# A change to a kernel

A Trainium2 kernel in raw Bass. Each change is traced through the code before it is run; then its result is given, and at the end why.

## The inputs

From the reference program:

~~~python
D_MODEL = 2048
BATCH = 1
SEQ = 256
DEPTH = 2
D_MIX = D_MODEL
HEAD_DIM = 128
N_HEADS_A = 8
N_HEADS_B = 8
D_A = N_HEADS_A * HEAD_DIM
D_B = N_HEADS_B * HEAD_DIM
IDX_HEADS = 16
IDX_DIM = 64
TOPK_MAX = 256
Q_BLOCK = 128
RET_CHUNK = 128
N_BUCKETS = 32
MAX_EXACT = 16
MAX_DISTANCE = 128
ROPE_BASE = 10000.0
EPS = 1e-6
IN_SIZES = (D_A, HEAD_DIM, HEAD_DIM, D_A, IDX_HEADS * IDX_DIM, IDX_DIM, IDX_HEADS, D_B, D_B, D_B, D_B)
N_IN = 2 * D_A + 2 * HEAD_DIM + IDX_HEADS * IDX_DIM + IDX_DIM + IDX_HEADS + 4 * D_B
DEPTH_2 = 1
CHUNK = 64
N_META = 16
SB_HEADS = 8
FOX_HEADS = 8
SB_WIDTH = SB_HEADS * HEAD_DIM
FOX_WIDTH = FOX_HEADS * HEAD_DIM
MIX_WIDTH = SB_WIDTH + FOX_WIDTH
C_IN = 3 * SB_WIDTH + 4 * FOX_WIDTH + FOX_HEADS
PEER_HEADS = 8
PEER_TOPK = 16
N_KEYS = 128
N_EXPERTS = N_KEYS * N_KEYS
D_KEY = 256
PEER_BLOCK = 128
_drawn_inputs = setup_inputs
def setup_inputs(seed=0):
    out = dict(first_inputs(seed))
    for name, value in second_inputs(seed + 1).items():
        if name != "x":
            out[name + "_2"] = value
    return out
def setup_inputs(seed=0):
    import zlib
    import numpy as np
    out = dict(_drawn_inputs(seed))
    spreads = {}
    factors = {'q_norm_gain': 6.737,
     'k_norm_gain': 6.798,
     'ret_norm_gain': 2.79,
     'fox_q_gain_2': 4.65,
     'fox_k_gain_2': 4.994,
     'sb_out_gain_2': 8.072,
     'fox_out_gain_2': 13.626,
     'norm_ffn_2': 7.933}
    for name, (base, spread) in spreads.items():
        noise = np.random.default_rng([zlib.crc32(name.encode()), seed]).standard_normal(out[name].shape)
        drawn = base * np.exp(spread * noise) if base else spread * noise
        out[name] = __import__('jax').numpy.asarray(drawn.astype(out[name].dtype))
    for name, factor in factors.items():
        out[name] = (out[name] * factor).astype(out[name].dtype)
    return out
~~~

## The kernel

This version passes the check below. Parts that the changes do not touch are left out, as marked.

~~~python
from contextlib import ExitStack
import numpy as np
import concourse.bass as bass
from concourse import mybir
# ... lines 5 to 10 stand in the diff
D = 2048
NK = 16
EPS = 1e-6
NEGV = -1.0e30
# ... lines 15 to 23 stand in the diff
         ("fox_q_gain_2", 1), ("fox_k_gain_2", 1), ("ret_norm_gain", 16), ("sb_out_gain_2", 8),
         ("fox_out_gain_2", 8)]
def constants():
    i = np.arange(128)
# ... lines 28 to 50 left out
class Lane:
    def __init__(self, sem):
        self.sem, self.n, self.q, self.seen = sem, 0, [], {}
    def now(self):
        return (self.sem, self.n)
    def wait(self, *marks):
        for m in marks:
# ... lines 58 to 60 left out
            self.q.append(lambda e, m=m: e.wait_ge(m[0], m[1]))
    def do(self, fn, *marks):
        self.wait(*marks)
        self.n += 1
        self.q.append(lambda e, fn=fn: fn(e).then_inc(self.sem, 1))
        return self.now()
    def then(self, fn, *marks):
        return self.do(fn, *marks, self.now())
    def plain(self, fn, *marks):
        self.wait(*marks)
        self.q.append(fn)
    def dma(self, sem, cnt, fn, *marks):
        self.wait(*marks)
        cnt[0] += 16
        self.q.append(lambda e, fn=fn: fn(e).then_inc(sem, 16))
        return (sem, cnt[0])
def mixer_peer_program(nc, I, out):
    with ExitStack() as ctx:
        def sb(name, shape, dt=F32):
            return ctx.enter_context(nc.sbuf_tensor(name, shape, dt))
# ... lines 81 to 91 stand in the diff
        SY = sb("SY", [128, 2560])
        CW = sb("CW", [128, NCW])
        cols = sb("cols", [128, 102])
        bcol = sb("bcol", [128, 96])
        cact = sb("cact", [128, 16])
        cs = sb("cs", [128, 2, 2, 64])
# ... lines 98 to 107 stand in the diff
        fcol = sb("fcol", [128, 2, 8])
        ident = CW[:, ID:ID + 128]
        ones = CW[:, ONE:ONE + 128]
        pp = [ctx.enter_context(nc.psum_tensor(f"pp{i}", [128, 512], F32)) for i in range(4)]
        side_bank, side_free = pp[3], [None]
        tp = [ctx.enter_context(nc.psum_tensor(f"tp{i}", [128, 1024], F32)) for i in range(2)]
        pp_free = [None] * 3
        tp_free = [[], []]
        tpn = [0]
        def pair():
            i = tpn[0] % 2
            tpn[0] += 1
            T.wait(*tp_free[i])
            return tp[i], i
        r_sem = [sem(f"s_r{i}") for i in range(NS)]
        r_cnt = [[0] for _ in range(NS)]
        r_free = [[] for _ in range(NS)]
        rn = [0]
        s_c, s_cn = sem("s_c"), [0]
        s_d, s_dn = [sem("s_d0"), sem("s_d1")], [[0], [0]]
        s_m, s_mn = [sem(f"s_m{j}") for j in range(3)], [[0], [0], [0]]
        s_o, s_on = sem("s_o"), [0]
        def load(src, shape):
            i = rn[0] % NS
            rn[0] += 1
            a, b = shape
            v = ring[:, i, 0:a * b].rearrange("p (a b) -> p a b", a=a)
            m = S_.dma(r_sem[i], r_cnt[i], lambda e: e.dma_start(v, src), *r_free[i])
            return v, m, i
        def mm(o, l, r, start, stop, *marks, skip=False, last=False):
            f = lambda e: e.matmul(o, l, r, start=start, stop=stop, skip_group_check=skip)
            if last:
                return T.do(f, *marks)
            T.plain(f, *marks)
        def tr(o, i, *marks, last=False, k=128):
            f = lambda e: e.transpose(o, i, ident[0:k, 0:k])
            if last:
                return T.do(f, *marks)
            T.plain(f, *marks)
        todo, other, side = [], [], []
# ... lines 148 to 155 left out
        def pump(rates):
            for k, q in ((0, todo), (1, other), (2, side)):
                owed[k] += rates[k]
                while owed[k] >= 1:
                    step(q)
                    owed[k] -= 1
# ... lines 162 to 164 left out
        def act(o, i, f, *marks, **kw):
            return A.then(lambda e: e.activation(o, i, f, **kw), *marks)
        def tt(o, a, b, op, *marks):
            return V.then(lambda e: e.tensor_tensor(o, a, b, op), *marks)
        def ts(o, a, s1, s2, op0, op1, *marks):
            if s2 is None:
                return V.then(lambda e: e.tensor_scalar(o, a, s1, None, op0), *marks)
            return V.then(lambda e: e.tensor_scalar(o, a, s1, s2, op0, op1), *marks)
# ... lines 173 to 176 left out
        def vcopy(o, i, *marks):
            return V.then(lambda e: e.tensor_copy(o, i), *marks)
# ... lines 179 to 189 left out
        A.dma(s_c, s_cn, lambda e: e.dma_start(CW[:, :], I["cw"]))
        stk = S[:, 0:128]
        stk2 = S[:, 128:256]
        r0 = 0
        for nm, nr in ROWS1:
            ap = I[nm]
            src = (ap if len(ap.shape) == 2 else ap.rearrange("(a n) -> a n", a=1)).rearrange("a (k p) -> (a k) p", p=128)
# ... lines 197 to 211 stand in the diff
            A.dma(s_c, s_cn, lambda e, q=q: e.dma_start(
                rb[32 * q:32 * q + 32, 8 * q:8 * q + 8], I["rel_bias"]), mz)
            A.dma(s_c, s_cn, lambda e, q=q: e.dma_start(
                rb0[32 * q + 1:32 * q + 32, 8 * q:8 * q + 8], I["rel_bias"][0:31, :]))
        c_in = A.dma(s_c, s_cn, lambda e: e.dma_start(x[:, :, :], x_d))
        pr, i = pair()
        tr(pr[:, 0:102], stk[0:102, :], c_in, k=102)
# ... lines 219 to 221 left out
        tp_free[i] = [c_col]
# ... lines 223 to 225 left out
            o += nr
        def col(nm, k=0, n=1):
            return cols[:, off[nm] + k:off[nm] + k + n]
        m = act(cact[:, :], col("c", 0, 16), ACT.Exp, c_col, scale=-1.0)
# ... lines 230 to 242 stand in the diff
            C1 = 6.28125
            C2 = float(np.float32(TP - C1))
            C2 = float(np.float32(np.round(C2 * 2 ** 21) / 2 ** 21))
            C3 = float(TP - C1 - C2)
            a2 = ang.rearrange("p (t n) -> p t n", t=2)
            for t in range(2):
                ts(a2[:, t, :], CW[:, INV:INV + 64], pf[:, t:t + 1], None, ALU.mult, None)
            for w in (1, 0):
                ts(kf, ang, 1.0 / TP, 0.25 * (1 - w), ALU.mult, ALU.add)
                vcopy(ki, kf)
                vcopy(kf, ki)
                r = cs[:, w, :, :].rearrange("p t n -> p (t n)")
                stt(r, kf, -C1, ang, ALU.mult, ALU.add)
                stt(r, kf, -C2, r, ALU.mult, ALU.add)
                stt(r, kf, -C3, r, ALU.mult, ALU.add)
                if w == 0:
# ... lines 259 to 265 stand in the diff
            for t in range(2):
                hit = TAB[:, 0:4096]
                for half in range(2):
                    hv = hit.rearrange("p (i q) -> p i q", q=128)
                    tt(hv, pk[:, t * 128:(t + 1) * 128].unsqueeze(1).to_broadcast([128, 32, 128]),
                       psf[:, half * 32:(half + 1) * 32].unsqueeze(2).to_broadcast([128, 32, 128]), ALU.subtract,
                       T.now())
                    mh = ts(hit, hit, CW[:, CUT:CUT + 1], None, ALU.is_ge, None)
# ... lines 274 to 278 left out
                    for q in range(2 if t == 0 else 4):
                        o, n = (0, 128) if t == 0 else (1024, 256)
                        uv = U[:, o:o + 8 * n].rearrange("p (h n) -> p h n", h=8)
                        k0 = 64 * q + 32 * half
# ... lines 283 to 287 left out
        def mod_done(l, g0, g1):
            mc = mcol[:, l, 4 * g0:4 * g1]
            tt(mc, mrow[:, 4 * g0:4 * g1], bcol[:, l * 48 + 4 * g0:l * 48 + 4 * g1], ALU.add)
            if g1 == 8:
                sc_ = mcol[:, l, 16:32]
                ts(sc_, sc_, 1.0, None, ALU.add, None)
                tt(sc_, sc_, col("norm_gain", 16 * l, 16), ALU.mult)
# ... lines 295 to 309 stand in the diff
            pr, i = pair()
            for b in range(4):
                m = mm(pr[:, b:b + 1], msum[:, b * 128:(b + 1) * 128], CW[:, ROW:ROW + 1], True, True, mc, last=(b == 3))
            msum_pe[0] = m
            tp_free[i] = [vcopy(mrow[:, 4 * g:4 * g + 4], pr[:, 0:4], m)]
        def mods(l, g0, g1):
            for g in range(g0, g1):
                yield from mod_group(l, g)
            mod_done(l, g0, g1)
        class Room:
            def __init__(self, s, small, half):
# ... lines 321 to 327 stand in the diff
        def row_norm(meta, squared=True):
            A.wait(V.now(), T.now())
            if not squared:
                for t in range(2):
# ... lines 332 to 335 left out
            if meta:
                act(P[0:16, 1, D:2 * D], P[0:16, 0, D:2 * D], ACT.Square, s_meta, accum_out=ss[0:16, 2:3])
                rstd(q1[0:16, 2:3], ss[0:16, 2:3], D, q2[0:16, 2:3], q3[0:16, 2:3], A.now())
            m = rstd(q1[:, 0:2], ss[:, 0:2], D, q2[:, 0:2], q3[:, 0:2], A.now())
            for t in range(2):
                m2 = act(P[:, t, 0:D], x[:, t, :], ACT.Copy, m, scale=q1[:, t:t + 1])
# ... lines 342 to 386 stand in the diff
            pr, i = pair()
            m = msum_pe[0] = mm(pr[0:16, 0:n], CW[:, SEL:SEL + 16], msum[:, 0:n], True, True, mc, last=True)
            tp_free[i] = [act(dst, pr[0:16, 0:n], ACT.Copy, m)]
            evac[0] = A.now()
        evac = [None]
        def head_rms(R, v, nh, p, *marks):
            f = v.rearrange("p (h d) -> p h d", h=nh)
            sq = R.S[0:p, 0:nh * 128].rearrange("p (h d) -> p h d", h=nh)
            tt(sq, f, f, ALU.mult, R.pe, R.act, *marks)
            red(R.ss[0:p, 0:nh], sq, ALU.add)
            rstd(R.q1[0:p, 0:nh], R.ss[0:p, 0:nh], 128, R.q2[0:p, 0:nh], R.q3[0:p, 0:nh])
            return tt(f, f, R.q1[0:p, 0:nh].unsqueeze(2).to_broadcast([p, nh, 128]), ALU.mult)
        def gate(g0, y0):
            for t in range(2):
# ... lines 401 to 409 stand in the diff
        def turn_heads(R, src, dst, nh, ready, **kw):
            for h0 in range(0, nh, 4):
                n = min(4, nh - h0)
                pr, i = pair()
# ... lines 414 to 421 left out
        def sparse(l, ready):
# ... lines 423 to 425 left out
            for t in range(2):
                ki = P[:, t, KI:KI + 64]
# ... lines 428 to 430 left out
            for e_ in range(2):
                for t in range(2):
                    o = e_ * 256 + t * 128
                    mt = tr(pr[:, o:o + 128], S[:, t * 256 + e_ * 128:t * 256 + e_ * 128 + 128], m,
                            last=(e_ == 1 and t == 1))
            mki = vcopy(KIT[:, :, :].rearrange("p a n -> p (a n)"), pr[:, 0:512], mt)
            tp_free[i] = [mki]
# ... lines 438 to 443 stand in the diff
                used = [V.now(), V.now()]
                for g in range(4):
                    pr, i = pair()
                    for b in range(2):
                        for e_ in range(2):
                            m = mm(pr[:, b * 512 + e_ * nk:b * 512 + (e_ + 1) * nk],
                                   TA[:, 2 * g + b, t * 128:(t + 1) * 128], KIT[:, e_, 0:nk], True, True,
                                   mq, mki, last=(b == 1 and e_ == 1))
# ... lines 452 to 474 left out
            for t in range(2):
                head_rms(R, P[:, t, QA:QA + 1024], 8, 128, ready[5])
                mk = head_rms(R, P[:, t, KA:KA + 128], 1, 128)
# ... lines 478 to 486 left out
            for t in range(2):
                nk = 128 * (t + 1)
                for g in range(2):
                    pr, i = pair()
                    for h in range(4):
                        o = (h // 2) * 512 + (h % 2) * nk
                        m = mm(pr[:, o:o + nk], TA[:, 4 * g + h, t * 128:(t + 1) * 128], KAT[:, 0:nk], True, True,
                               mq, last=(h == 3))
# ... lines 495 to 512 left out
                    for h in range(4):
                        for kt in range(nt):
                            o = (h * nt + kt) * 128
                            m = tr(pr[:, o:o + 128], s4[:, h, kt * 128:(kt + 1) * 128], me,
                                   last=(h == 3 and kt == nt - 1))
# ... lines 518 to 535 left out
        def retention(half, ready):
            R, S = RY, RY.S
# ... lines 538 to 554 left out
            for g in (2 * half, 2 * half + 1):
                if g % 2 == 0:
# ... lines 557 to 559 left out
                    for mq in turn_heads(R, lambda t, h: P[:, t, KB + (h0 + h) * 128:KB + (h0 + h + 1) * 128], TK, 4, mr,
                                         scale=SC):
# ... lines 562 to 564 left out
                md = G.dma(s_d[b], s_dn[b], lambda e, g=g, dmt=dmt: e.dma_start(
                    dmt, I["dm"][:, 2 * g:2 * g + 2, :].rearrange("p h n -> p (h n)")), dm_free[b])
                pr, i = pair()
                for h in range(2):
                    hh = 2 * (g % 2) + h
                    mm(pr[:, h * 512:h * 512 + 256], TK[:, hh, 0:128], TQ[:, hh, :], True, True, mq)
                    m = mm(pr[:, h * 512 + 256:h * 512 + 384], TK[:, hh, 128:256], TQ[:, hh, 128:256], True, True,
                           last=True)
# ... lines 573 to 579 left out
                for h in range(2):
# ... lines 581 to 583 left out
                    m = mm(pr[:, 512 + h * 128:640 + h * 128], st[:, h, 256:384], P[:, 1, vb:vb + 128], False, True,
                           last=True)
# ... lines 586 to 590 left out
            for t in range(2):
                c0 = QB + 512 * half
# ... lines 593 to 599 left out
        def cgroups(*spans):
            r = []
            for c0, n, w in spans:
                r += [(c0 + j * w, w) for j in range(n)]
            return r
        def square(n, t, m):
            act(SY[:, t * 512:t * 512 + 512], x[:, t, n * 512:(n + 1) * 512], ACT.Square, m, RY.pe,
# ... lines 607 to 614 stand in the diff
            pass
        todo.append(tables())
        side += [mods(0, 8, 12), mods(1, 0, 8), mods(1, 8, 12)]
# ... lines 618 to 625 stand in the diff
            def after(n):
                ready[n] = A.now()
                if n == 3:
                    todo.append(sparse(l, ready))
                if n == 8:
                    other.append(retention(0, ready))
                if n == 11:
                    other.append(retention(1, ready))
# ... lines 634 to 643 stand in the diff
            if l == 0:
# ... lines 645 to 654 stand in the diff
            for k0 in range(0, NK, 8):
                for k in range(k0, k0 + 8):
                    md = ts(S[:, (k - k0) * 128:(k - k0 + 1) * 128], ident, mcol[:, l, 32 + k:33 + k], None, ALU.mult,
                            None, T.now(), A.now())
                pr, i = pair()
# ... lines 660 to 683 stand in the diff
        A.wait(T.now(), V.now())
        def meta(c0, w):
            for a, b in ((SK, MSK), (SV, MSV), (FK, MFK), (FV, MFV)):
                if a <= c0 < a + 1024:
                    return 0, PM[:, b + c0 - a:b + c0 - a + w]
            if c0 + w > FL:
                return FL - c0, PM[:, MFL:MFL + 8]
            return None
        def turn_keys(R, src, msrc, TB, ready, **kw):
# ... lines 693 to 697 left out
            mk = act(TB[:, :, 0:16], pr[:, 0:64].rearrange("p (h n) -> p h n", h=4), ACT.Copy, m, **kw)
            tp_free[i] = [mk]
            yield mk
        def stick(half, ready):
            R, S = RY, RY.S
            TA = R.H[:, 0:1024].rearrange("p (h n) -> p h n", h=4)
            TB = R.H[:, 1024:2112].rearrange("p (h n) -> p h n", h=4)
# ... lines 705 to 709 left out
            for g in (2 * half, 2 * half + 1):
                if g % 2 == 0:
                    h0 = 2 * g
                    for _ in turn_heads(R, lambda t, h: P[:, t, SQ + (h0 + h) * 128:SQ + (h0 + h + 1) * 128], TA, 4, ready):
                        yield
                    for mk in turn_keys(R, lambda t, h: P[:, t, SK + (h0 + h) * 128:SK + (h0 + h + 1) * 128],
                                        lambda h: PM[:, MSK + (h0 + h) * 128:MSK + (h0 + h + 1) * 128], TB, ready):
                        yield
                pr, i = pair()
                for h in range(2):
                    hh = 2 * (g % 2) + h
                    mm(pr[:, h * 512:h * 512 + 256], TB[:, hh, 16:144], TA[:, hh, :], True, True, mk)
                    m = mm(pr[:, h * 512 + 256:h * 512 + 384], TB[:, hh, 144:272], TA[:, hh, 128:256], True, True,
                           last=True)
                tp_free[i] = [ts(zx, pr.rearrange("p (h n) -> p h n", h=2)[:, :, 0:384], SC, None, ALU.mult, None,
                                 m, R.pe, R.act)]
                pr, i = pair()
                for h in range(2):
                    m = mm(pr[0:16, h * 256:(h + 1) * 256], TB[:, 2 * (g % 2) + h, 0:16], TA[:, 2 * (g % 2) + h, :], True, True,
                           last=True)
                tp_free[i] = [ts(zm, pr[0:16, 0:512].rearrange("p (h n) -> p h n", h=2), SC, None, ALU.mult, None, m)]
                mz = V.now()
# ... lines 732 to 791 left out
        def fox(half, ready):
            R, S, mx, rs, q1 = RX, RX.S, RX.mx, RX.rs, RX.q1
            TA = R.H[:, 0:1024].rearrange("p (h n) -> p h n", h=4)
            TB = R.H[:, 1024:2112].rearrange("p (h n) -> p h n", h=4)
            tru = CW[:, TRU:TRU + 128]
# ... lines 797 to 803 stand in the diff
                    act(e1, e1, ACT.Exp, scale=-1.0)
                    m = act(e1, e1, ACT.Ln, bias=1.0)
                    stt(f, f, 0.0, e1, ALU.min, ALU.subtract, m)
                mf = V.now()
                pr, i = pair()
# ... lines 809 to 825 left out
            for g in (2 * half, 2 * half + 1):
                if g % 2 == 0:
                    h0 = 2 * g
                    for _ in turn_heads(R, lambda t, h: P[:, t, FQ + (h0 + h) * 128:FQ + (h0 + h + 1) * 128], TA, 4, mr,
                                        scale=gq):
# ... lines 831 to 840 left out
                for t in range(2):
# ... lines 842 to 885 left out
                    for h in range(2):
# ... lines 887 to 889 left out
                        for kt in range(1, nt):
                            m = mm(pr[:, o:o + 128], pT[:, h, kt * 128:(kt + 1) * 128],
                                   P[:, kt - 1, FV + hv:FV + hv + 128], False, kt == nt - 1, last=True)
                    R.pe = m
                    tp_free[i] = [tt(P[:, t, FQ + g * 256:FQ + (g + 1) * 256].rearrange("p (h d) -> p h d", h=2),
                                     pr[:, 0:256].rearrange("p (h d) -> p h d", h=2),
                                     rs[:, 0:2].unsqueeze(2).to_broadcast([128, 2, 128]), ALU.mult, m)]
# ... lines 897 to 912 stand in the diff
            if n in (3, 9):
                other.append(stick(n // 9, A.now()))
# ... lines 915 to 967 stand in the diff
        tf = hx[:, 2560:2816].rearrange("p (b k) -> p b k", b=16)
        bv = hx[:, 2816:2944].rearrange("p (h k) -> p h k", h=8)
        bj = hx[:, 2944:3072].bitcast(U32)
        bh = hx[:, 3072:3200].bitcast(U32)
        fa = hx[:, 3200:3328]
        fi = [hx[:, 3328:3456], hx[:, 3456:3584]]
# ... lines 974 to 978 left out
        V.wait(T.now(), A.now())
# ... lines 980 to 992 left out
        def choose(t, h0):
# ... lines 994 to 1023 left out
            stt(fa[:, j2], fi[0][:, j2], 128.0, fi[1][:, j2], ALU.mult, ALU.add)
            mi[t, h0] = vcopy(ix[:, t, j2], fa[:, j2])
            c3 = co[:, t, :].rearrange("p (h k) -> p h k", h=8)[:, h2, :]
            m = tt(c3, bv[:, h2, :], bv[:, h2, 0:1].to_broadcast([128, 2, 16]), ALU.subtract)
            m = act(c3, c3, ACT.Exp, m)
            red(ss[:, 0:2], c3, ALU.add, m)
# ... lines 1030 to 1045 stand in the diff
            for j in range(j0, j0 + 32):
                u, m, i = gather(I["peer_u_2"], t, j, mi[t, j0 // 16])
                g_free[i] = V.then(lambda e, u=u, j=j: e.tensor_tensor_reduce(
                    out=u, in0=u, in1=hn[t], scale=1.0, scalar=0.0, op0=ALU.mult, op1=ALU.add,
# ... lines 1050 to 1058 left out
        G.wait(T.now(), V.now(), A.now())
        scores(0)
        todo.append(choose(0, 0))
        drain(todo)
        for t in range(2):
            for h0 in range(0, 8, 2):
# ... lines 1065 to 1070 stand in the diff
        for t in range(2):
            m = act(aa[:, t, :], aa[:, t, :], ACT.Gelu, V.now())
            tt(co[:, t, :], co[:, t, :], aa[:, t, :], ALU.mult, m)
        o_d = out.rearrange("a (t p) d -> (a p) t d", p=128)
# ... lines 1075 to 1104 left out
~~~

## The check

Each version is built for the chip and then run in the instruction-level simulator with its race detector on. The run must end, and the outputs must be finite and agree with the reference within bounds. A version can fail by a data race, a semaphore race, a deadlock, NaN or inf, wrong values, a read of memory that it has not written, or a refusal by the build. The simulator fills memory that was never written with NaN and refuses most reads of bytes that still belong to an earlier tile.

## Change 1, to the kernel above

~~~diff
--- before.py
+++ after.py
@@ -5,6 +5,7 @@
 ALU = mybir.AluOpType
 ACT = mybir.ActivationFunctionType
 F32 = mybir.dt.float32
+FR = mybir.dt.float32r
 I32 = mybir.dt.int32
 U32 = mybir.dt.uint32
 AX = mybir.AxisListType.X
@@ -15,9 +16,9 @@
 TAKEN = -3.0e38
 SC = 128.0 ** -0.5
 QA, KA, VA, GA, QI, KI, WI, QB, KB, VB, GB = (0, 1024, 1152, 1280, 2304, 3328, 3392, 3408, 4432, 5456, 6480)
-NIN = 7504
+GBP, FHP = (QI, 6144)
+NP = 6496
 SQ, SK, SV, FQ, FK, FV, FG, FL = (0, 1024, 2048, 3072, 4096, 5120, 6144, 7168)
-CIN = 7176
 MSK, MSV, MFK, MFV, MFL = (0, 1024, 2048, 3072, 4096)
 ID, ONE, TRL, TRU, NTT, SM, NSM, INV, CUT, SEL, ROW, NCW = (0, 128, 256, 384, 512, 640, 768, 896, 976, 980, 996, 1000)
 ROWS1 = [("c", 16), ("norm_gain", 32), ("norm_mix_2", 16), ("q_norm_gain", 2), ("k_norm_gain", 2),
@@ -81,11 +82,15 @@
         def sem(name):
             return ctx.enter_context(nc.semaphore(name))
         V, A, T, G, S_ = (Lane(sem("l_" + n)) for n in ("v", "a", "t", "g", "s"))
-        NS = 5
+        NS, NB = 5, 2
         x = sb("x", [128, 2, D])
-        hT = sb("hT", [128, NK, 272])
-        P = sb("P", [128, 2, NIN])
-        ring = sb("ring", [128, NS, 2048])
+        hH = sb("hH", [128, NK, 256], FR)
+        hL = sb("hL", [128, NK, 256], FR)
+        hM = sb("hM", [128, NK, 32])
+        P = sb("P", [128, 2, NP])
+        ring = sb("ring", [128, NS, 1024])
+        wH = [sb(f"wH{j}", [128, 1024], FR) for j in range(NB)]
+        wL = [sb(f"wL{j}", [128, 1024], FR) for j in range(NB)]
         U = sb("U", [128, 4608])
         TAB = sb("TAB", [128, 4224])
         S = sb("S", [128, 2560])
@@ -98,10 +103,9 @@
         mcol = sb("mcol", [128, 2, 48])
         mrow = sb("mrow", [128, 48])
         msum = sb("msum", [128, 512])
-        KIT = sb("KIT", [128, 2, 256])
-        KAT = sb("KAT", [128, 256])
-        IW = sb("IW", [128, 256])
-        NEG = sb("NEG", [128, 384])
+        MI = sb("MI", [128, 1408])
+        KIT = MI[:, 0:512].rearrange("p (a n) -> p a n", a=2)
+        KAT, IW, NEG = MI[:, 512:768], MI[:, 768:1024], MI[:, 1024:1408]
         sm = sb("sm", [128, 160])
         smy = sb("smy", [128, 120])
         lf = sb("lf", [128, 3, 8])
@@ -197,15 +201,15 @@
             A.dma(s_c, s_cn, lambda e, r=r0, n=nr, s=src: e.dma_start(stk[r:r + n, :], s))
             r0 += nr
         A.dma(s_c, s_cn, lambda e: e.dma_start(stk2[0:96, :], I["b_mod"].rearrange("a (k p) -> (a k) p", p=128)))
-        posr = S[:, 256:512].bitcast(I32)
-        posc = S[:, 512:514].bitcast(I32)
-        poss = S[:, 516:580].bitcast(I32)
-        rb, rb0 = S[:, 584:616], S[:, 616:648]
+        posr = S[:, 1256:1512].bitcast(I32)
+        posc = S[:, 1512:1514].bitcast(I32)
+        poss = S[:, 1516:1580].bitcast(I32)
+        rb, rb0 = S[:, 1584:1616], S[:, 1616:1648]
         A.dma(s_c, s_cn, lambda e: e.dma_start(posr, I["positions"][0, :].partition_broadcast(128)))
         for t in range(2):
             A.dma(s_c, s_cn, lambda e, t=t: e.dma_start(
                 posc[:, t:t + 1], I["positions"][0, t * 128:(t + 1) * 128].rearrange("(p a) -> p a", a=1)))
-        mz = V.then(lambda e: e.memset(S[:, 584:648], 0.0))
+        mz = V.then(lambda e: e.memset(S[:, 1584:1648], 0.0))
         for q in range(4):
             A.dma(s_c, s_cn, lambda e, q=q: e.dma_start(
                 poss[32 * q:32 * q + 32, :], I["positions"][0, 64 * q:64 * q + 64].partition_broadcast(32)))
@@ -230,13 +234,13 @@
         ts(cact[:, :], cact[:, :], 1.0, None, ALU.add, None, m)
         recip(cact[:, :], cact[:, :])
         c_act = tt(cact[:, :], cact[:, :], col("c", 0, 16), ALU.mult)
-        cs_done = [None]
+        cs_done, qi_read = [None], [None]
         def tables():
-            pf = S[:, 648:650]
-            pk = S[:, 652:908]
-            ang = S[:, 908:1036]
-            kf = S[:, 1036:1164]
-            ki = S[:, 1164:1292].bitcast(I32)
+            pf = S[:, 1648:1650]
+            pk = S[:, 1652:1908]
+            ang = S[:, 1908:2036]
+            kf = S[:, 2036:2164]
+            ki = S[:, 2164:2292].bitcast(I32)
             vcopy(pf, posc, c_in)
             vcopy(pk, posr)
             TP = 6.283185307179586
@@ -259,7 +263,7 @@
                     ts(r, r, 0.5 * np.pi, None, ALU.add, None)
                 m = ts(r, r, 3.1415925, -3.1415925, ALU.min, ALU.max)
                 cs_done[0] = act(r, r, ACT.Sin, m)
-            psf = S[:, 1292:1356]
+            psf = S[:, 2292:2356]
             vcopy(psf, poss)
             tt(rb, rb, rb0, ALU.subtract)
             yield
@@ -295,15 +299,16 @@
             mod_ready[l, g1] = V.now()
         msum_pe = [None]
         def mod_group(l, g):
-            for pc in range(4):
-                w, m, i = load(I["w_mod"][l, pc * 512:(pc + 1) * 512, g * 512:(g + 1) * 512]
-                               .rearrange("(k p) n -> p k n", p=128), (4, 512))
-                for k in range(4):
-                    kk = 4 * pc + k
-                    fin = mm(side_bank[32 * k:32 * k + 32, :], cact[:, kk:kk + 1].to_broadcast([128, 32]), w[:, k, :],
-                             pc == 0, pc == 3, m, c_act, side_free[0] if pc == 0 else None, last=(k == 3))
+            for pc in range(8):
+                w, m, i = load(I["w_mod"][l, pc * 256:(pc + 1) * 256, g * 512:(g + 1) * 512]
+                               .rearrange("(k p) n -> p k n", p=128), (2, 512))
+                for k in range(2):
+                    kk = 2 * pc + k
+                    q = 32 * (kk % 4)
+                    fin = mm(side_bank[q:q + 32, :], cact[:, kk:kk + 1].to_broadcast([128, 32]), w[:, k, :],
+                             kk < 4, kk >= 12, m, c_act, side_free[0] if pc == 0 else None, last=(k == 1))
                 r_free[i] = [fin]
-                if pc < 3:
+                if pc < 7:
                     yield
             mc = side_free[0] = act(msum[:, :], side_bank[:, :], ACT.Copy, fin, msum_pe[0])
             yield
@@ -321,7 +326,7 @@
                 self.S, self.H = s, half
                 self.ss, self.q1, self.q2, self.q3 = (small[:, 24 * j:24 * j + 24] for j in range(4))
                 self.mx, self.rs, self.m8 = small[:, 96:104], small[:, 104:112], small[:, 112:120]
-                self.pe = self.act = None
+                self.pe = self.act = self.vec = None
         RX = Room(S, sm, TAB[:, 0:2112])
         RY = Room(SY, smy, TAB[:, 2112:4224])
         ss, q1, q2, q3 = RX.ss, RX.q1, RX.q2, RX.q3
@@ -342,45 +347,70 @@
             if meta:
                 m2 = act(P[0:16, 1, D:2 * D], P[0:16, 0, D:2 * D], ACT.Copy, scale=q1[0:16, 2:3])
             return m2
-        def to_hT(src, ready, ev, extra=()):
+        def to_h(src, ready, ev):
             for k0 in range(0, NK, 4):
+                R = (RX, RY)[k0 // 4 % 2]
+                tmp = R.S[:, 0:1024]
                 pr, i = pair()
                 for k in range(k0, k0 + 4):
                     for t in range(2):
                         o = (k - k0) * 256 + t * 128
                         m = tr(pr[:, o:o + 128], src(t, k), ready, last=(k == k0 + 3 and t == 1))
-                fr = []
                 for k in range(k0, k0 + 4):
-                    fr.append(ev(k, hT[:, k, 0:256], pr[:, (k - k0) * 256:(k - k0 + 1) * 256], m))
-                tp_free[i] = fr
-            return fr
+                    e = ev(k, tmp[:, (k - k0) * 256:(k - k0 + 1) * 256], pr[:, (k - k0) * 256:(k - k0 + 1) * 256], m,
+                           R.pe, R.act, R.vec)
+                tp_free[i] = [e]
+                th = tmp.rearrange("p (k n) -> p k n", k=4)
+                mh = A.then(lambda e_, k0=k0, th=th: e_.activation(hH[:, k0:k0 + 4, :], th, ACT.Copy), e)
+                ml = V.do(lambda e_, k0=k0, th=th: e_.tensor_tensor(hL[:, k0:k0 + 4, :], th, hH[:, k0:k0 + 4, :].bitcast(F32),
+                                                               ALU.subtract), mh)
+                R.act, R.vec = mh, ml
+            return ml
+        w_n = [0]
+        w_free = [None] * NB
+        def split(wd, c0, w, pc):
+            raw, m, i = load(wd[pc * 256:(pc + 1) * 256, c0:c0 + w].rearrange("(k p) n -> p k n", p=128), (2, w))
+            j = w_n[0] % NB
+            w_n[0] += 1
+            hi, lo = (b[j][:, 0:2 * w].rearrange("p (k n) -> p k n", k=2) for b in (wH, wL))
+            mh = A.do(lambda e: e.activation(hi, raw, ACT.Copy), m, w_free[j])
+            ml = V.do(lambda e: e.tensor_tensor(lo, raw, hi.bitcast(F32), ALU.subtract), mh, w_free[j])
+            r_free[i] = [ml]
+            return raw, hi, lo, m, ml, i, j
+        def three(o, l, r, first, final, *marks, skip=False, last=False):
+            mm(o, l[0], r[0], first, False, *marks, skip=skip)
+            mm(o, l[0], r[1], False, False, skip=skip)
+            return mm(o, l[1], r[0], False, final, skip=skip, last=last)
         def project(wd, groups, ready, store, after=None, meta=None, rates=lambda n: (1, 1, 1)):
-            for n, (c0, w) in enumerate(groups):
+            pieces = [(n, c0, w, pc) for n, (c0, w) in enumerate(groups) for pc in range(8)]
+            ahead = [split(wd, *pieces[0][1:])]
+            for q, (n, c0, w, pc) in enumerate(pieces):
+                if q + 1 < len(pieces):
+                    ahead.append(split(wd, *pieces[q + 1][1:]))
+                raw, hi, lo, m, ml, i, j = ahead.pop(0)
                 bk = [(2 * n) % 3, (2 * n + 1) % 3]
                 md = meta(c0, w) if meta else None
-                for pc in range(4):
-                    wt, m, i = load(wd[pc * 512:(pc + 1) * 512, c0:c0 + w]
-                                    .rearrange("(k p) n -> p k n", p=128), (4, w))
-                    for t in range(2):
-                        for k in range(4):
-                            kk = pc * 4 + k
-                            fin = mm(pp[bk[t]][:, 0:w], hT[:, kk, t * 128:(t + 1) * 128], wt[:, k, :],
-                                     kk == 0, kk == 15, m, *ready, pp_free[bk[t]] if kk == 0 else None,
-                                     last=(k == 3))
-                        if pc == 3:
-                            pp_free[bk[t]] = store(n, c0, w, t, pp[bk[t]][:, 0:w], fin)
-                    if md:
-                        lo, dst = md
-                        for k in range(4):
-                            kk = pc * 4 + k
-                            fin = mm(side_bank[32 * k:32 * k + 32, 0:w - lo], hT[:, kk, 240:272], wt[:, k, lo:w],
-                                     pc == 0, pc == 3, side_free[0] if pc == 0 else None, last=(k == 3))
-                        if pc == 3:
-                            side.append(meta_sum(dst, w - lo, fin))
-                    r_free[i] = [fin]
-                    pump(rates(n))
-                if after:
+                for t in range(2):
+                    for k in range(2):
+                        kk = pc * 2 + k
+                        hs = hH[:, kk, t * 128:(t + 1) * 128], hL[:, kk, t * 128:(t + 1) * 128]
+                        fin = three(pp[bk[t]][:, 0:w], hs, (hi[:, k, :], lo[:, k, :]), kk == 0, kk == 15,
+                                    ml, *ready, pp_free[bk[t]] if kk == 0 else None, last=(k == 1))
+                    if pc == 7:
+                        pp_free[bk[t]] = store(n, c0, w, t, pp[bk[t]][:, 0:w], fin)
+                w_free[j] = fin
+                if md:
+                    o, dst = md
+                    for k in range(2):
+                        kk = pc * 2 + k
+                        fin = mm(side_bank[32 * (kk % 4):32 * (kk % 4) + 32, 0:w - o], hM[:, kk, :], raw[:, k, o:w],
+                                 kk < 4, kk >= 12, m, side_free[0] if pc == 0 else None, last=(k == 1))
+                    r_free[i] = r_free[i] + [fin]
+                    if pc == 7:
+                        side.append(meta_sum(dst, w - o, fin))
+                if pc == 7 and after:
                     after(n)
+                pump(rates(n))
         def meta_sum(dst, n, fin):
             side_free[0] = mc = act(msum[:, 0:n], side_bank[:, 0:n], ACT.Copy, fin, msum_pe[0])
             yield
@@ -401,9 +431,9 @@
                 y = P[:, t, y0:y0 + 1024]
                 tt(y, y, P[:, t, g0:g0 + 1024], ALU.mult)
                 yield
-        def store_gate(c0, w, t, ps, m, silu):
-            g = P[:, t, c0:c0 + w]
-            m = act(g, ps, ACT.Exp, m, scale=-1.0)
+        def store_gate(p0, w, t, ps, m, silu, over=None, at=None):
+            g = P[:, t, p0:p0 + w] if p0 is not None else at
+            m = act(g, ps, ACT.Exp, m, over, scale=-1.0)
             ts(g, g, 1.0, None, ALU.add, None, m)
             m = recip(g, g)
             return tt(g, g, ps, ALU.mult) if silu else m
@@ -438,6 +468,7 @@
             yield
             for mq in turn_heads(R, lambda t, h: P[:, t, QI + h * 128:QI + (h + 1) * 128], TA, 8, ready[3]):
                 yield
+            qi_read[0] = T.now()
             yield
             for t in range(2):
                 nk = 128 * (t + 1)
@@ -607,8 +638,10 @@
                 accum_out=ss[:, 8 + 4 * t + n:9 + 4 * t + n])
             RY.act = A.now()
         def store_p(n, c0, w, t, ps, m):
-            if GA <= c0 < QI or c0 >= GB:
+            if GA <= c0 < QI:
                 return store_gate(c0, w, t, ps, m, True)
+            if c0 >= GB:
+                return store_gate(GBP + c0 - GB, w, t, ps, m, True, qi_read[0])
             return act(P[:, t, c0:c0 + w], ps, ACT.Copy, m)
         early = row_norm(False, squared=False)
         for _ in mods(0, 0, 8):
@@ -618,8 +651,8 @@
         for l in range(2):
             m = mod_ready[l, 8]
             mn = row_norm(False) if l else early
-            ev = lambda k, o, ps, mk: ts(o, ps, mcol[:, l, 16 + k:17 + k], mcol[:, l, k:k + 1], ALU.mult, ALU.add, mk)
-            to_hT(lambda t, k: P[:, t, k * 128:(k + 1) * 128], mn, ev)
+            ev = lambda k, o, ps, *mk: ts(o, ps, mcol[:, l, 16 + k:17 + k], mcol[:, l, k:k + 1], ALU.mult, ALU.add, *mk)
+            ready_h = to_h(lambda t, k: P[:, t, k * 128:(k + 1) * 128], mn, ev)
             A.wait(T.now())
             groups = cgroups((QI, 3, 368), (KA, 1, 256), (QA, 2, 512), (QB, 1, 512), (KB, 1, 512), (VB, 1, 512),
                              (QB + 512, 1, 512), (KB + 512, 1, 512), (VB + 512, 1, 512), (GA, 2, 512), (GB, 2, 512))
@@ -634,10 +667,10 @@
                 if n == 13:
                     todo.append(gate(GA, QA))
                 if n == 15:
-                    other.append(gate(GB, QB))
+                    other.append(gate(GBP, QB))
             ready = {}
-            project(I["w_in"][l], groups, [V.now()], store_p, after,
-                    rates=lambda n: (1.0 if n < 14 else 2.0, 0.75 if n < 12 else 1.2, 1.0))
+            project(I["w_in"][l], groups, [ready_h], store_p, after,
+                    rates=lambda n: (0.5 if n < 14 else 1.0, 0.4 if n < 12 else 0.6, 1.0))
             while todo or other:
                 step(todo)
                 step(other)
@@ -645,10 +678,10 @@
                 while (0, 12) not in mod_ready:
                     step(side)
             gr = off["ret_norm_gain"] + 8 * l
-            def ev(k, o, ps, mk):
+            def ev(k, o, ps, *mk):
                 if k < 8:
-                    return act(o, ps, ACT.Copy, mk)
-                return act(o, ps, ACT.Copy, mk, scale=cols[:, gr + k - 8:gr + k - 7])
+                    return act(o, ps, ACT.Copy, *mk)
+                return act(o, ps, ACT.Copy, *mk, scale=cols[:, gr + k - 8:gr + k - 7])
             my = V.now()
             ysrc = lambda t, k: P[:, t, (QA if k < 8 else QB - 1024) + k * 128:(QA if k < 8 else QB - 1024) + (k + 1) * 128]
             gb = TAB[:, 0:2048]
@@ -660,24 +693,24 @@
                 for b in range(2):
                     m = mm(pr[:, b * 512:(b + 1) * 512], ones, S[:, b * 512:(b + 1) * 512], True, True, md, last=True)
                 tp_free[i] = [vcopy(gb[:, k0 * 128:(k0 + 8) * 128], pr[:, :], m)]
-            to_hT(ysrc, my, ev)
-            ready = A.now()
+            ready_h = to_h(ysrc, my, ev)
             def store_x(n, c0, w, t, ps, m):
                 tmp = S[:, 1024 + t * 512:1024 + (t + 1) * 512]
                 r = tt(tmp, ps, gb[:, c0:c0 + w], ALU.mult, m)
                 square(n, t, tt(x[:, t, c0:c0 + w], x[:, t, c0:c0 + w], tmp, ALU.add))
                 return r
-            project(I["w_out"][l], cgroups((0, 4, 512)), [ready], store_x)
+            project(I["w_out"][l], cgroups((0, 4, 512)), [ready_h], store_x)
             drain(side)
         PM = U[0:16, 0:4104]
         s_meta = G.dma(s_m[0], s_mn[0], lambda e: e.dma_start(P[0:16, 0, D:2 * D], I["meta_tokens_2"]), V.now(), T.now(), A.now())
         mn = row_norm(True)
-        ev = lambda k, o, ps, mk: ts(o, ps, col("norm_mix_2", k), None, ALU.mult, None, mk)
-        to_hT(lambda t, k: P[:, t, k * 128:(k + 1) * 128], mn, ev)
+        ev = lambda k, o, ps, *mk: ts(o, ps, col("norm_mix_2", k), None, ALU.mult, None, *mk)
+        ready_h = to_h(lambda t, k: P[:, t, k * 128:(k + 1) * 128], mn, ev)
         pr, i = pair()
         for k in range(NK):
             m = tr(pr[:, k * 16:(k + 1) * 16], P[0:16, 1, D + k * 128:D + (k + 1) * 128], k=16, last=(k == 15))
-        tp_free[i] = [tt(hT[:, :, 256:272], pr[:, 0:256].rearrange("p (k n) -> p k n", k=16),
+        V.then(lambda e: e.memset(hM[:, :, 0:16], 0.0))
+        tp_free[i] = [tt(hM[:, :, 16:32], pr[:, 0:256].rearrange("p (k n) -> p k n", k=16),
                          col("norm_mix_2", 0, 16).unsqueeze(2).to_broadcast([128, 16, 16]), ALU.mult, m)]
         bf = sm[:, 128:136]
         m_bf = G.dma(s_m[1], s_mn[1], lambda e: e.dma_start(bf, I["b_forget_2"].rearrange("a h -> (a h)").partition_broadcast(128)))
@@ -797,7 +830,7 @@
             if half == 0:
                 for t in range(3):
                     p = 16 if t == 2 else 128
-                    v = PM[:, MFL:MFL + 8] if t == 2 else P[:, t, FL:FL + 8]
+                    v = PM[:, MFL:MFL + 8] if t == 2 else P[:, t, FHP + 336:FHP + 344]
                     f, e1 = lf[0:p, t, :], q1[0:p, 0:8]
                     tt(f, v, bf_s[0:p, :], ALU.add, ready)
                     act(e1, f, ACT.Abs, V.now())
@@ -897,16 +930,22 @@
                     yield
             if half:
                 yield from out_rms(R, FQ)
+        def gate_fox():
+            for t in range(2):
+                for y0, g in ((FQ, MI[:, t * 688:(t + 1) * 688]), (FQ + 688, P[:, t, FHP:FHP + 336])):
+                    y = P[:, t, y0:y0 + g.shape[1]]
+                    tt(y, y, g, ALU.mult)
+                yield
         bf_s = sm[:, 120:128]
         vcopy(bf_s, bf, m_bf)
         halves = [(c + 512 * h, 1, 512) for h in range(2) for c in (SQ, SK, SV, FQ, FK, FV)]
         groups = cgroups((FG + 688, 1, 344), *halves, (FG, 2, 344))
         def store_2(n, c0, w, t, ps, m):
             if c0 == FG + 688:
-                r = store_gate(c0, 336, t, ps[:, 0:336], m, False)
-                return act(P[:, t, FL:FL + 8], ps[:, 336:344], ACT.Copy, r)
+                r = store_gate(FHP, 336, t, ps[:, 0:336], m, False)
+                return act(P[:, t, FHP + 336:FHP + 344], ps[:, 336:344], ACT.Copy, r)
             if c0 >= FG:
-                return store_gate(c0, w, t, ps, m, False)
+                return store_gate(None, w, t, ps, m, False, at=MI[:, t * 688 + c0 - FG:t * 688 + c0 - FG + w])
             return act(P[:, t, c0:c0 + w], ps, ACT.Copy, m)
         def after(n):
             drain(side)
@@ -915,53 +954,58 @@
             if n in (6, 12):
                 todo.append(fox(n // 12, A.now()))
             if n == 14:
-                todo.append(gate(FG, FQ))
-        project(I["w_in_2"][0], groups, [V.now()], store_2, after, meta, rates=lambda n: (1.0 if n < 13 else 2, 1.0, 1))
+                todo.append(gate_fox())
+        ready_h = V.now()
+        project(I["w_in_2"][0], groups, [ready_h], store_2, after, meta, rates=lambda n: (0.5 if n < 13 else 1, 0.5, 1))
         while todo or other:
             step(todo)
             step(other)
         ysrc = lambda t, k: P[:, t, (SQ if k < 8 else FQ - 1024) + k * 128:(SQ if k < 8 else FQ - 1024) + (k + 1) * 128]
         g0 = off["sb_out_gain_2"]
-        ev = lambda k, o, ps, mk: act(o, ps, ACT.Copy, mk, scale=cols[:, g0 + k:g0 + k + 1])
-        to_hT(ysrc, V.now(), ev)
+        ev = lambda k, o, ps, *mk: act(o, ps, ACT.Copy, *mk, scale=cols[:, g0 + k:g0 + k + 1])
+        ready_h = to_h(ysrc, V.now(), ev)
         def store_h(n, c0, w, t, ps, m):
             m = tt(x[:, t, c0:c0 + w], x[:, t, c0:c0 + w], ps, ALU.add, m)
             square(n, t, m)
             return m
-        project(I["w_out_2"][0], cgroups((0, 4, 512)), [A.now()], store_h)
+        project(I["w_out_2"][0], cgroups((0, 4, 512)), [ready_h], store_h)
         nf = U[:, 0:2048]
         m_nf = G.dma(s_m[2], s_mn[2], lambda e: e.dma_start(nf, I["norm_ffn_2"][0, :].partition_broadcast(128)),
                      T.now(), A.now(), V.now())
         mn = row_norm(False)
-        hn = P[:, 0, 0:2048], P[:, 0, 2048:4096]
+        hn = P[:, 1, 0:2048], P[:, 1, 2048:4096]
         for t in (1, 0):
             mh = tt(hn[t], P[:, t, 0:D], nf, ALU.mult, mn, m_nf)
-        ev = lambda k, o, ps, mk: act(o, ps, ACT.Copy, mk)
-        to_hT(lambda t, k: hn[t][:, k * 128:(k + 1) * 128], mh, ev)
-        ready = A.now()
+        ev = lambda k, o, ps, *mk: act(o, ps, ACT.Copy, *mk)
+        ready_h = to_h(lambda t, k: hn[t][:, k * 128:(k + 1) * 128], mh, ev)
         qT = TAB[:, 0:4096].rearrange("p (b n) -> p b n", b=16)
-        for g in range(4):
-            pr, pi = pair()
-            for pc in range(4):
-                wt, m, i = load(I["peer_w_query_2"][0, pc * 512:(pc + 1) * 512, g * 512:(g + 1) * 512]
-                                .rearrange("(k p) n -> p k n", p=128), (4, 512))
-                for b in range(4):
-                    for k in range(4):
-                        kk = pc * 4 + k
-                        fin = mm(pr[:, b * 256:(b + 1) * 256], wt[:, k, b * 128:(b + 1) * 128], hT[:, kk, 0:256],
-                                 kk == 0 and b % 2 == 0, kk == 15, m, ready, skip=True, last=(k == 3))
-                r_free[i] = [fin]
-            tp_free[pi] = [act(qT[:, 4 * g:4 * g + 4, :], pr[:, :].rearrange("p (b n) -> p b n", b=4), ACT.Copy, fin)]
-        sk, m, i = load(I["peer_sub_keys_2"][0].rearrange("h s n c -> n (h s) c"), (16, 128))
+        pieces = [(g, pc) for g in range(4) for pc in range(8)]
+        ahead = [split(I["peer_w_query_2"][0], 0, 512, 0)]
+        for q, (g, pc) in enumerate(pieces):
+            if q + 1 < len(pieces):
+                ahead.append(split(I["peer_w_query_2"][0], 512 * pieces[q + 1][0], 512, pieces[q + 1][1]))
+            raw, hi, lo, m, ml, i, j = ahead.pop(0)
+            if pc == 0:
+                pr, pi = pair()
+            for b in range(4):
+                for k in range(2):
+                    kk = pc * 2 + k
+                    ws = hi[:, k, b * 128:(b + 1) * 128], lo[:, k, b * 128:(b + 1) * 128]
+                    fin = three(pr[:, b * 256:(b + 1) * 256], ws, (hH[:, kk, :], hL[:, kk, :]),
+                                kk == 0 and b % 2 == 0, kk == 15, ml, ready_h, skip=True, last=(k == 1))
+            w_free[j] = fin
+            if pc == 7:
+                tp_free[pi] = [act(qT[:, 4 * g:4 * g + 4, :], pr[:, :].rearrange("p (b n) -> p b n", b=4), ACT.Copy, fin)]
         skT = S[:, 0:2048]
         for b0 in (0, 8):
+            sk, m, i = load(I["peer_sub_keys_2"][0].rearrange("h s n c -> n (h s) c")[:, b0:b0 + 8, :], (8, 128))
             pr, pi = pair()
             for b in range(8):
-                mt = tr(pr[:, b * 128:(b + 1) * 128], sk[:, b0 + b, :], m, last=True)
-            tp_free[pi] = [vcopy(skT[:, b0 * 128:(b0 + 8) * 128], pr[:, :], mt)]
-        r_free[i] = [mt]
+                mt = tr(pr[:, b * 128:(b + 1) * 128], sk[:, b, :], m, last=True)
+            tp_free[pi] = [vcopy(skT[:, b0 * 128:(b0 + 8) * 128], pr[:, :], mt, RX.act)]
+            r_free[i] = [mt]
         msk = V.now()
-        hx = hT[:, :, :].rearrange("p k n -> p (k n)")
+        hx = P[:, 0, 0:4352]
         oh = hx[:, 0:2048].rearrange("p (h k a) -> p h k a", h=8, k=16)
         tv = hx[:, 2048:2304].rearrange("p (b k) -> p b k", b=16)
         ti = hx[:, 2304:2560].bitcast(U32).rearrange("p (b k) -> p b k", b=16)
@@ -1030,16 +1074,16 @@
             recip(ss[:, 0:2], ss[:, 0:2])
             tt(c3, c3, ss[:, 0:2].unsqueeze(2).to_broadcast([128, 2, 16]), ALU.mult)
             yield
-        NG = NS + 6
-        Pf = P[:, :, :].rearrange("p t n -> p (t n)")
-        gs = [ring[:, j, :] for j in range(NS)] + [Pf[:, 4096 + j * 2048:4096 + (j + 1) * 2048] for j in range(5)] + [SY[:, 0:2048]]
-        g_sem = [sem(f"s_g{j}") for j in range(NG)]
-        g_cnt = [[0] for _ in range(NG)]
-        g_free = [None] * NG
-        gn = [0]
+        rf = ring[:, :, :].rearrange("p s n -> p (s n)")
+        gs = [rf[:, 0:2048], rf[:, 2048:4096], P[:, 0, 4400:6448], P[:, 1, 4096:6144], SY[:, 0:2048],
+              TAB[:, 0:2048], TAB[:, 2048:4096], S[:, 0:2048]]
+        g_sem = [sem(f"s_g{j}") for j in range(8)]
+        g_cnt = [[0] for _ in range(8)]
+        g_free = [None] * 8
+        g_order = [0, 1, 2, 3, 4]
         def gather(tab, t, j, mi):
-            i = gn[0] % NG
-            gn[0] += 1
+            i = g_order.pop(0)
+            g_order.append(i)
             return gs[i], G.dma(g_sem[i], g_cnt[i], lambda e: e.indirect_dma_start(
                 gs[i], None, tab[0], bass.IndirectOffsetOnAxis(ap=ix[:, t, j:j + 1], axis=0)), mi, g_free[i]), i
         def dots(t, j0, between):
@@ -1065,6 +1109,9 @@
                 if (t, h0) != (1, 6):
                     if h0 == 6:
                         scores(1)
+                        for j in (5, 6, 7):
+                            g_free[j] = T.now()
+                            g_order.append(j)
                     todo.append(choose(*((t, h0 + 2) if h0 < 6 else (1, 0))))
                 dots(t, 16 * h0, True)
                 drain(todo)
~~~

### Trace

**Step 1, the hunks in order.**
- Header: `FR` (float32r), `GBP = QI`, `FHP = 6144`, `NP = 6496`.
- Buffers: `hT` becomes `hH`, `hL`, `hM`. `P` shrinks, `ring` slots become 1024 wide, and `wH`/`wL` have two slots each.
- `MI` now holds KIT, KAT, IW and NEG.
- Startup and `tables` scratch in `S` moves up by 1000 columns.
- `mod_group` runs 8 pieces of 2 k; `Room.vec` is added.
- `to_h`, `split`, `three` and `project` are new or rewritten.
- `store_gate` takes a destination and an extra mark; `qi_read` is added; pump rates change.
- The meta tokens go to `hM`.
- The fox gates are stored in `MI` and at `FHP`; `gate_fox` is added.
- In the PEER part, `hn`, `hx`, the query loop, the sub-key loads and the gather slots move.

**Step 2, space.** In bytes per partition: x, hH, hL 49152; hM 2048; P 51968; ring 20480; wH and wL 16384; U 18432; TAB 16896; S and SY 20480. CW, cols, bcol, cact, cs, mcol, mrow and msum add 4000+408+384+64+1024+384+192+2048 = 8504. MI is 5632, and sm, smy, lf, fcol 1280. The total is 211256. The Trainium skill's SBUF page gives about 208 KiB, so about 1,600 remain. The old total by the same count was 206008. PSUM is still 4 + 2×2 = 8 banks. It fits on the printed allocations.

**Step 3, ring and split slots.** `load` for (2,512) or (8,128) uses exactly 1024 columns. Piece 0 uses w slot 0 and piece 1 slot 1. Inside q=1, `split` for piece 2 takes slot 0 and waits `w_free[0]`, the fin of piece 0, set at the end of q=0. The last `split`, piece 127 of 128 for `w_in`, is emitted at q=126 after fin(125) was recorded. `w_n` and `w_free` persist into the next projection.
Could ring slot i be reused before the meta matmul reads `raw`? `r_free[i] = [ml]` is set first, and `r_free[i] + [fin]` follows after just one more load; reuse comes five loads later. `ml` waits `mh`, so both readers are covered. Every wait names a mark already emitted, so no cycle can form.

**Step 4, legality and arithmetic of the split.** The high part is written by ScalarE as FR and the low part by VectorE as FR, both in SBUF. The residual is taken against `hi.bitcast(F32)`. `three` adds hH·hi + hH·lo + hL·hi, and both operands are FR in each product. Moving widths are 512, 368, 344 and 256, all even and within one bank. `first` applies only to the first product and `final` only to the third, so one group spans 48 matmuls. Only lo·lo is dropped. The skill does not say how float32r rounds; a compensated product is the safe form.

**Step 5, side bank.** kk = 2pc+k, quadrant 32·(kk%4). pc=0 starts quadrants 0 and 1, pc=1 starts 2 and 3, and kk 12..15 stop. Does the start at pc=1 erase pc=0? The PSUM page limits the clear to bank × written quadrants, so it does not. `side_free` is waited at pc 0 and TensorE is in order. In the second mixer `after` drains `side` before the next piece.

**Step 6, `to_h`.** k0 = 0, 4, 8, 12 alternate S and SY, columns 0:1024. The third trip waits `R.act` = mh and `R.vec` = ml of the first. `hH` is rewritten after `e`, which waits a transpose issued behind the previous projection's matmuls; the TensorE page says matmuls start and complete in program order. `ml` last implies the last `mh` and all earlier `hL` writes by count.
Does `tmp` in S destroy pending `tables` inputs? These now occupy 1256:1648 and scratch 1648:2356, above 1024. The gamma diagonals in S 0:1024 are read by matmuls ahead of the transposes that `ev` waits on. `square` writes SY after a later VectorE mark, so `ml` has finished reading.

**Step 7, GB over QI.** GB groups 14 and 15 go to 2304:2816 and 2816:3328; KI at 3328 is untouched. The first write is `act(g, ps, ACT.Exp, m, over, ...)` with `qi_read[0]`. Might that be None or stale? `sparse` enters after n=3. Groups 4 to 13 give 80 pieces at 0.5 = 40 steps, after 16 for `tables`. `qi_read[0] = T.now()` comes after KI work and the two batches of `turn_heads`, a few yields. The unseen yield counts leave wide margin. Whether lines 452 to 474 reuse QI is not printed.

**Step 8, fox gates.** Group 0 stores 336 columns at 6144:6480 and FL at 6480:6488, inside 6496. Groups 13 and 14 fill MI t·688+0:344 and +344:688, ending at 1376 of 1408. `gate_fox` multiplies 688 + 336 = 1024 columns in matching order. The printed readers of KIT and KAT are in `sparse`; `A.wait(T.now(), V.now())` stands before the new writes. IW and NEG readers are in omitted lines.

**Step 9, meta.** The old stationary slice 240:272 held meta in its last 16 columns; `hM` puts zeros in 0:16 and meta in 16:32, matching `SEL`. `ready_h = V.now()` before `project` covers both writes.

**Step 10, PEER.** `hn[1]` is made before `hn[0]` overwrites P[:,1,0:2048], in chained VectorE order. `hx` takes P[:,0,0:4352]; gather slots take 4400:6448 and P[:,1,4096:6144], all disjoint. The query banks start only for b even at kk 0; b odd finds clear bits and overwrites, then adds. `skT` waits `RX.act`, closing the read of S by `mh`. Slots 5 to 7 (qT, skT) join only after `scores(1)` with `g_free[j] = T.now()`, and each gather waits it. The final phase and any use of TAB, S or the removed names there is in lines left out.

**Step 11, weighing.** No printed line yields a fault. The riskiest new access is the gather into qT and skT, closed by `g_free[j] = T.now()`; next is GB over QI, closed by `qi_read[0]`. Remaining risk lies in thin space, float32r rounding and omitted lines. The forecast is a pass.

Verdict before the run: it passes the check (chance of passing: 73 in 100).

### Result

The version passed the check.

## Why change 1 passed

A near version failed with a data race:

~~~text
RaceCondition: Single-core race (core 0)
WRITE(S) without proper synchronization with prior op READ(S) which is DVE instruction #586, but this WRITE is only synchronized with DVE instructions through #585.
Prior Instruction I-5428 : DVE TensorTensor wait:S[l_a]>=245 out=[dt.float32r@hL_set:[[4096, 128], [1, 1024]]] in=[dt.float32@S_set:[[2560, 128], [1, 1024]], dt.float32@hH_set:[[4096, 128], [1, 1024]]] op=AluOpType.subtract  update:S[l_v]++1
[cut]
~~~

From that version to this one (the hunks that bear on the fault; 9 others are left out):

~~~diff
--- before.py
+++ after.py
@@ -328,5 +327,5 @@
                 self.ss, self.q1, self.q2, self.q3 = (small[:, 24 * j:24 * j + 24] for j in range(4))
                 self.mx, self.rs, self.m8 = small[:, 96:104], small[:, 104:112], small[:, 112:120]
-                self.pe = self.act = None
+                self.pe = self.act = self.vec = None
         RX = Room(S, sm, TAB[:, 0:2112])
         RY = Room(SY, smy, TAB[:, 2112:4224])
@@ -360,5 +359,5 @@
                 for k in range(k0, k0 + 4):
                     e = ev(k, tmp[:, (k - k0) * 256:(k - k0 + 1) * 256], pr[:, (k - k0) * 256:(k - k0 + 1) * 256], m,
-                           R.pe, R.act)
+                           R.pe, R.act, R.vec)
                 tp_free[i] = [e]
                 th = tmp.rearrange("p (k n) -> p k n", k=4)
@@ -366,5 +365,5 @@
                 ml = V.do(lambda e_, k0=k0, th=th: e_.tensor_tensor(hL[:, k0:k0 + 4, :], th, hH[:, k0:k0 + 4, :].bitcast(F32),
                                                                ALU.subtract), mh)
-                R.act = mh
+                R.act, R.vec = mh, ml
             return ml
         w_n = [0]
~~~

The most fragile place is the shared scratch `tmp = R.S[:, 0:1024]` in `to_h`. Trips k0 = 0 and 8 both use `S`; 4 and 12 use `SY`. In each trip two engines read `tmp`: `mh` (ScalarE, writes `hH`) and `ml` (VectorE, writes `hL`). When `ev` is a ScalarE `act`, the write of trip k0 = 8 must wait for both readers of trip 0. `R.act, R.vec = mh, ml`, with `R.vec` passed to `ev`, supplies both marks.

The near version stored only `R.act = mh` and passed `R.pe, R.act`. `ml` itself waits on `mh`, so a wait on `mh` says nothing about `ml`. The message fits: prior op #586 is a subtract that reads 1024 columns of `S` and writes `hL`, and the later write is ordered with VectorE only through #585. The writer is not named; likely it is the `act` of trip k0 = 8 in a `to_h` with a ScalarE `ev`. Where `ev` is `ts`, `V.then` waits on the lane's own count, which already covers `ml`.

The deciding rule, from the message and the code: a rewrite must be ordered after every reader, here by waits that cover both `mh` and `ml`. The Trainium skill's architecture page agrees that engines synchronize only through semaphores.

On a chip. No chip run of this version is shown, and a pass in the simulator leaves that open.

The trace in hindsight. The forecast was right. Step 6 decided it: it names "`R.act` = mh and `R.vec` = ml of the first", the very pair whose second half the near version lacked. Step 11 ranked the gathers over `qT` and `skT` as riskiest and did not name this reuse, though step 6 had closed it. The sums recount to 211256 and 206008 bytes, with about 1,600 left. The pass settles the doubts about space and about float32r rounding within the check's bounds. Step 7's "wide margin" was a guess over unprinted yields, and steps 7, 8 and 10 left later uses of QI, of IW and NEG, and of the final-phase buffers to lines left out.

To carry over. When a change makes two engines read one reused scratch tile, check that the next writer is ordered after the last read of each reader. A wait on the first reader does not cover a second reader that itself waits for the first.
